# A change to a kernel

A Trainium2 kernel in raw Bass. Each change is traced through the code before it is run; then its result is given, and at the end why.

## The inputs

From the reference program:

~~~python
D_MODEL = 2048
BATCH = 1
SEQ = 256
DEPTH = 1
CHUNK = 64
MIX_WIDTH = D_MODEL
CONV_CH = MIX_WIDTH // 2
SSM_CH = MIX_WIDTH - CONV_CH
CONV_WIDTH = 31
SSM_GROUP_WIDTH = 16
SSM_GROUPS = SSM_CH // SSM_GROUP_WIDTH
SSM_STATE = 64
IN_COLS = 2 * CONV_CH + 2 * SSM_CH
N_GROUPS = 4
EXPERTS_PER_GROUP = 8
TOP_K = 2
D_EXPERT = 512
EPS = 1e-6
kernel_name = 'hymba_conformer_s5_hmoe_trunk'
~~~

The reference program's inputs, by name, type and shape:

~~~text
x: float32 [1, 256, 2048]
c: float32 [1, 2048]
w_ada: float32 [1, 2048, 12288]
b_ada: float32 [1, 12288]
norm1_g: float32 [1, 2048]
w_in: float32 [1, 2048, 4096]
conv_w: float32 [1, 31, 1024]
conv_b: float32 [1, 1024]
conv_ln_g: float32 [1, 1024]
conv_ln_b: float32 [1, 1024]
ssm_a_re: float32 [1, 64, 64]
ssm_a_im: float32 [1, 64, 64]
ssm_b_re: float32 [1, 64, 64, 16]
ssm_b_im: float32 [1, 64, 64, 16]
ssm_c_re: float32 [1, 64, 16, 64]
ssm_c_im: float32 [1, 64, 16, 64]
ssm_d: float32 [1, 1024]
ssm_log_dt: float32 [1, 64]
out_norm_conv_g: float32 [1, 1024]
out_norm_ssm_g: float32 [1, 1024]
w_out: float32 [1, 2048, 2048]
norm2_g: float32 [1, 2048]
router_group_w: float32 [1, 2048, 4]
router_group_b: float32 [1, 4]
router_expert_w: float32 [1, 4, 2048, 8]
router_expert_b: float32 [1, 4, 8]
exp_w_gate: float32 [1, 4, 8, 2048, 512]
exp_w_up: float32 [1, 4, 8, 2048, 512]
exp_w_down: float32 [1, 4, 8, 512, 2048]
final_norm_g: float32 [2048]
~~~

## The kernel

This version passes the check below. Parts that the changes do not touch are left out, as marked.

~~~python
import math
from contextlib import ExitStack
import concourse.bass as bass
from concourse import mybir
ALU = mybir.AluOpType
ACT = mybir.ActivationFunctionType
AX = mybir.AxisListType
F32 = mybir.dt.float32
I32 = mybir.dt.int32
U32 = mybir.dt.uint32
P = 128
D = 2048
T = 256
TT = T // P
KD = D // P
CH = 1024
CT_ = CH // P
TAPS = 31
PAD = TAPS - 1
G, HG, S = 64, 16, 64
PAIRS = G // 2
QUADS = PAIRS // 4
HALF = T // 2
NG, NE, F = 4, 8, 512
EXP = NG * NE
SLOTS = 64
BE = 4
NB = EXP // BE
JOBS = (T // SLOTS) * NB
N = 512
EPS = 1e-6
MAGIC = 1.5 * 2.0 ** 23
TWO_PI_DOWN = 6.283185
PI_DOWN = 3.1415925
# ... lines 35 to 37 left out
RING = 12
UNIT = 2048
A_UNITS, B_UNITS, C_UNITS, D_UNITS = 36, 92, 16, 48
SCALE, CHUNK_0, SHIFT = 0, 16, 20
def ring_use(n):
    if n < A_UNITS:
        if CHUNK_0 <= n < SHIFT:
            return 8 + n - CHUNK_0, 0
        n = n - 4 if n >= SHIFT else n
        return n % 8, n // 8
    r, s = divmod(n - A_UNITS, RING)
    return s, r + (4 if s < 8 else 1)
def turn(n):
    if CHUNK_0 <= n < SHIFT:
        return n + KD
    return n - 4 if SHIFT <= n < A_UNITS else n
D_BASE = A_UNITS + B_UNITS + C_UNITS
JOB_ORDER = [(stage, pr, u, x) for pr in range(2) for stage in range(2) for u in range(4) for x in range(2)] + \
    [(2, pr, u, x) for pr in range(2) for u in range(4) for x in range(2)]
STEPS = [(pr, stage, u) for pr in range(2) for stage in range(2) for u in range(4)]
D_USES = [13 if s < 8 else 10 for s in range(RING)]
CHUNKS = [(2048, "u"), (1024, "gate"), (0, "value"), (1536, "gate"), (512, "value"), (2560, "u"),
          (3072, "out_gate"), (3584, "out_gate")]
FIRST_TILE = [0, 0, 0, 4, 4, 4, 0, 4]
U_CHUNKS, VALUE_CHUNKS = (0, 5), (2, 4)
ADA_PARTS = [2, 3, 4, 5]
DRIVE_AT = [4, 5, 7, 8, 24, 26, 28, 30]
READ_AT = [7, 8, 10, 11, 28, 30, 32, 34]
SUM_AT = [25, 27, 29]
SIDE_STEPS = 35
def side_jobs(g):
    return [("drive", q) for q in range(QUADS) if DRIVE_AT[q] == g] + \
        [("read", q) for q in range(QUADS) if READ_AT[q] == g] + \
        [("sum", n) for n in range(3) if SUM_AT[n] == g]
def tile_stored(q):
    return 2 * U_CHUNKS[q // 4] + (q % 4) // 2 + 1
def trunk(nc, a, out):
    ctx = ExitStack()
    with ctx:
        def sb(name, shape, dt=F32):
            return ctx.enter_context(nc.sbuf_tensor(name, shape, dt))
        def sem(name):
            return ctx.enter_context(nc.semaphore(name))
        ring = sb("ring", [P, RING, UNIT])
        KB = 256
        arena = sb("arena", [P, 122 * KB])
        def at(kb, words, parts=P):
            o = int(kb * KB)
            return arena[0:parts, o:o + words]
# ... lines 87 to 114 left out
        gtmp = at(90, 4 * KB).rearrange("p (b n) -> p b n", b=2)
        xT = at(16, 16 * KB).rearrange("p (k t) -> p k t", k=KD)
        x1p = at(32, 16 * KB).rearrange("p (t k q) -> p t k q", t=TT, k=KD)
        acc = x1
        yexp = [at(kb, 8 * KB).rearrange("p (n c) -> p n c", n=4) for kb in (48, 4)]
# ... lines 120 to 122 left out
        onehot = at(0, 2 * KB).rearrange("p (x s) -> p x s", x=TT * BE)
        pick = at(62, 2 * KB).rearrange("p (t s) -> p t s", t=TT)
        wpick = at(64, 2 * KB).rearrange("p (t s) -> p t s", t=TT)
        junk = at(2, 2 * KB)
# ... lines 127 to 134 left out
        g2 = sb("g2", [P, KD])
        mod = sb("mod", [P, 6, KD])
        bada = sb("bada", [P, 4, KD])
        own = sb("own", [P, 32])
# ... lines 139 to 158 left out
        def small(shape, dt_=F32, parts=P):
            words = math.prod(shape)
            v = arena[0:parts, place[0]:place[0] + words]
            place[0] += words
            if dt_ != F32:
                v = v.bitcast(dt_)
            if len(shape) == 2:
                v = v.rearrange("p (a b) -> p a b", a=shape[0])
            if len(shape) == 3:
                v = v.rearrange("p (a b c) -> p a b c", a=shape[0], b=shape[1])
            return v
        before = small([P])
# ... lines 171 to 202 left out
        ps = ctx.enter_context(nc.psum_tensor("ps", [P, 8, N], F32))
        ab_dram = nc.dram_tensor("scale_shift_scratch", [2, D], F32, kind="Internal").ap()
        gate_dram = nc.dram_tensor("gate_scratch", [2, D], F32, kind="Internal").ap()
# ... lines 206 to 316 left out
        wpicks_ready = sem("weighted_picks_ready")
        gathered = sem("tokens_gathered")
        tok_even = sem("tokens_even_stored")
        tok_odd = sem("tokens_odd_stored")
        picks_turned = sem("picks_turned")
        scatter_ready = sem("scatter_ready")
# ... lines 323 to 343 left out
        def col(v):
            return v.rearrange("(p k) -> p k", k=KD)
        B_LIST, PART_END = [], []
        ada = 0
        for g in range(4, 32):
            if g > 4:
                B_LIST.append((g, "in", g // 4, g % 4))
            for _ in range(3 if g < 20 and g % 2 else 2):
                B_LIST.append((g, "ada", ada // KD, ada % KD))
                ada += 1
# ... lines 354 to 358 left out
        C_ORDER = [(n, q) for n in range(3) for q in (0, 1)] + [(n, q) for n in range(3) for q in (2, 3)] \
            + [(3, q) for q in range(4)]
        OUT_BANKS = [(0, 1), (4, 5), (2, 3), (0, 1)]
# ... lines 362 to 368 left out
            def start(n, s, dst, src):
                if s in last_user:
                    sp.wait_ge(consumed, turn(last_user[s]) + 1)
                last_user[s] = n
                sp.dma_start(dst, src).then_inc(landed[s], 16)
            def w_in_unit(n, chunk, k):
                s, _u = ring_use(n)
                c0 = CHUNKS[chunk][0]
                start(n, s, ring[:, s, :].rearrange("p (k n) -> p k n", k=4), w_in[:, 4 * k:4 * k + 4, c0:c0 + N])
# ... lines 378 to 404 left out
            def job_units(j, e0):
                for m, (stage, pr, u, x) in enumerate(JOB_ORDER):
                    s = m % RING
                    e = e0 + (2 * pr + x)
                    sp.wait_ge(consumed, j * D_UNITS + (D_BASE + m - RING + 1))
                    if stage < 2:
                        w = (w_gate, w_up)[stage]
                        src = w[bass.ds(e, 1), :, u * UNIT:(u + 1) * UNIT].rearrange("e p n -> (e p) n")
                    else:
                        src = w_down[bass.ds(e, 1), u * P:(u + 1) * P, :].rearrange("e p n -> (e p) n")
                    sp.dma_start(ring[:, s, :], src).then_inc(landed[s], 16)
# ... lines 416 to 430 left out
        def _(pe):
            mm = nc.tensor.matmul
            def tr(dst, src, k):
                return nc.tensor.transpose(dst, src, ident[0:k, 0:k])
            def ada_unit(n, bank, k):
                s, u = ring_use(n)
                pe.wait_ge(landed[s], 16 * (u + 1))
                for j in range(4):
                    last = mm(ps[32 * j:32 * j + 32, bank, :], ccol[:, k:k + 1].to_broadcast([P, 32]), ring[:, s, j * N:(j + 1) * N],
                              start=(k == 0), stop=(k == KD - 1), skip_group_check=True)
                return last
            def turn_x(b):
                for k in (2 * b, 2 * b + 1):
                    for t in range(TT):
                        pe.wait_ge(x_normed, t + 1)
                        if b >= 4:
                            pe.wait_ge(x_stored, b - 3)
                        o = (k % 2) * T + t * P
                        last = tr(ps[:, 4 + b % 4, o:o + P], xr[:, t, k:D:KD], P)
                last.then_inc(x_turned, 1)
            def chunk_unit(n, it, u):
                s, use = ring_use(n)
                pe.wait_ge(landed[s], 16 * (use + 1))
                for kk in range(4):
# ... lines 455 to 459 left out
                    for j in range(4):
                        if k == 0 and it > 0 and j % 2 == 0:
                            pe.wait_ge(chunk_stored, 2 * it - 1 + j // 2)
                        last = mm(ps[:, j // 2, (j % 2) * T:(j % 2 + 1) * T],
                                  ring[:, s, kk * N + j * P:kk * N + (j + 1) * P], hT[:, k, :],
                                  start=(k == 0 and j % 2 == 0), stop=(k == KD - 1), skip_group_check=True)
                return last
            pe.wait_ge(c_silu, 1)
# ... lines 468 to 527 left out
            for i in range(4):
                s, _u = ring_use(CHUNK_0 + i)
                for j in range(4):
                    k = 4 * i + j
                    last = mm(ps[32 * j:32 * j + 32, 3, :], mod[:, 0, k:k + 1].to_broadcast([P, 32]),
                              ring[:, s, j * N:(j + 1) * N], start=(i == 0), stop=(i == 3), skip_group_check=True)
                last.then_inc(consumed, 1)
            pe.drain().then_inc(shift_rows, 1)
            pe.wait_ge(shift_rows_kept, 1)
            for j in range(4):
                last = mm(ps[:, 3, j:j + 1], modrow[:, j * P:(j + 1) * P], thirty_second, start=True, stop=True)
            last.then_inc(shift_columns, 1)
            def channel_sum(n):
                pe.wait_ge(sum_consts, 1)
                pe.wait_ge(reduced, n + 1)
                if n < 3:
                    pe.wait_ge(side_stored, sum(g < SUM_AT[n] for g in READ_AT))
                    if n:
                        pe.wait_ge(sum_kept, n)
                else:
                    pe.wait_ge(drive_read, QUADS)
                mm(ps[:, 3 if n < 3 else 7, 0:T], mean_w, csum, start=True, stop=True).then_inc(sums, 1)
            def side(g):
                for job, q in side_jobs(g):
                    if job == "drive":
# ... lines 553 to 556 left out
                        for c in range(2):
                            for r in range(4):
                                rr = slice(32 * r, 32 * r + 32)
                                last = mm(ps[:, 4 + r, c * T:(c + 1) * T], driveT[rr, c, q, :], uT[rr, q, :],
                                          start=True, stop=True)
                        last.then_inc(drive_done, 1)
                    elif job == "read":
# ... lines 564 to 569 left out
                        b = q % 2
                        mm(ps[:, 3, 0:T], skip[:, :], uT[:, q, :], start=True, stop=False, skip_group_check=True)
                        for c, w, x in ((0, 0, 0), (0, 1, 1), (1, 0, 1), (1, 1, 0)):
                            for r in range(4):
                                last = mm(ps[32 * r:32 * r + 32, 3, 0:T], readT[:, c, q, 32 * r:32 * r + 32],
                                          rot[:, b, w, r, x * T:(x + 1) * T], start=False,
                                          stop=(c == 1 and w == 1), skip_group_check=True)
                        last.then_inc(side_done, 1)
                    else:
                        channel_sum(q)
            for g in range(4, 32):
                for m, (step, kind, i, k) in enumerate(B_LIST):
# ... lines 582 to 588 left out
                    else:
                        if k == 0 and i:
                            pe.wait_ge(ada_copied, i)
                        if k == 0 and i == 0:
                            pe.wait_ge(shift_ready, 1)
                        ada_unit(n, 2, k).then_inc(consumed, 1)
# ... lines 595 to 598 left out
            def out_units(ms):
                for m in ms:
# ... lines 601 to 613 left out
                    for kk in range(4):
                        for t in range(TT):
                            if m == 12 and kk == 0:
                                pe.wait_ge(x1_ready, t + 1)
                            first = q == 0 and kk == 0
                            end = q == 3 and kk == 3
                            last = mm(ps[:, OUT_BANKS[c][t], :], src[:, k0 + kk, t * P:(t + 1) * P],
                                      ring[:, s, kk * N:(kk + 1) * N], start=first, stop=end, skip_group_check=True)
                    last.then_inc(consumed, 1)
                    if q == 3:
# ... lines 624 to 637 left out
            def logits(n):
                for k in range(4 * n, 4 * n + 4):
                    if k < 14:
                        pe.wait_ge(x1_kept, k // 2 + 1)
                    else:
                        pe.wait_ge(x1_last_kept, 1)
                    last = mm(ps[0:NG + EXP, 4, 0:T], wr[:, k, :], x1T[:, k, :], start=(k == 0), stop=(k == KD - 1),
                              skip_group_check=True)
                return last
            out_units([0])
            side(33)
            out_units([1])
            side(34)
            out_units([2, 3])
            channel_sum(3)
            out_units([4])
            pe.wait_ge(ab_landed, 16)
            tr(ps[:, 6, 0:2 * KD], ab_rows, 2 * KD).then_inc(ab_turned, 1)
            out_units(range(5, 10))
            turn_x1(0)
            out_units([10, 11])
            turn_x1(1)
            out_units([12, 13])
            turn_x1(2)
            pe.wait_ge(weights_ready, 1)
            pe.wait_ge(token_consts, 1)
            mm(ps[:, 5, 0:NG + EXP], ones, wrbs, start=True, stop=True).then_inc(lbias_done, 1)
            logits(0)
            logits(1)
            out_units([14, 15])
            logits(2)
            turn_x1(3)
            logits(3).then_inc(logits_done, 1)
            pe.wait_ge(logits_biased, 1)
            for t in range(TT):
                last = tr(ps[:, 1, t * 64:t * 64 + NG + EXP], lgT[:, t * P:(t + 1) * P], NG + EXP)
            last.then_inc(logits_turned, 1)
            pe.wait_ge(sel_ready, 1)
            mm(ps[:, 2, 0:EXP], before, sel[:, 0, 2, :], start=True, stop=True)
            mm(ps[:, 2, EXP:2 * EXP], before, sel[:, 1, 2, :], start=True, stop=False)
            mm(ps[:, 2, EXP:2 * EXP], ones, sel[:, 0, 2, :], start=False, stop=True)
            mm(ps[:, 2, 2 * EXP:3 * EXP], ones, sel[:, 0, 2, :], start=True, stop=False)
            mm(ps[:, 2, 2 * EXP:3 * EXP], ones, sel[:, 1, 2, :], start=False, stop=True).then_inc(rank_done, 1)
            def gather(j, i):
                if i == 0:
                    pe.wait_ge(picks_ready, j + 1)
                for k in (2 * i, 2 * i + 1):
                    if k >= 2:
                        pe.wait_ge((tok_even, tok_odd)[k % 2], j * 8 + k // 2)
                    for t in range(TT):
                        last = mm(ps[:, 6 + k % 2, 0:T], x1p[:, t, k, :], pick[:, t, :], start=(t == 0), stop=(t == 1))
                    last.then_inc(gathered, 1)
            def weights(j, m):
                for x in range(2):
                    s = (m + x) % RING
                    pe.wait_ge(landed[s], j * 64 + 16 * (D_USES[s] + (m + x) // RING + 1))
            def gate_up(j, i):
                pr, stage, u = STEPS[i]
                if pr == 0 and stage == 0:
                    pe.wait_ge(tok_even, j * 8 + 2 * u + 2)
                    pe.wait_ge(tok_odd, j * 8 + 2 * u + 2)
                if pr == 1 and u == 0:
                    if stage == 0:
                        pe.wait_ge(gate_silu, j * 2 + 1)
                    else:
                        pe.wait_ge(hidden_ready, j * 2 + 1)
                weights(j, 2 * i)
                for kk in range(4):
                    for x in range(2):
                        s = (2 * i + x) % RING
                        k = 4 * u + kk
                        slot = (2 * pr + x) * SLOTS
                        last = mm(ps[64 * x:64 * x + 64, stage, :], xT[:, k, slot:slot + SLOTS],
                                  ring[:, s, kk * N:(kk + 1) * N], start=(k == 0),
                                  stop=(k == KD - 1), skip_group_check=True)
                        if kk == 3:
                            last.then_inc(consumed, 1)
                if u == 3:
                    pe.drain().then_inc((gate_done, up_done)[stage], 1)
            def turn_hidden(j, pr):
                pe.wait_ge(hidden_ready, j * 2 + pr + 1)
                for i in range(4):
                    last = tr(ps[:, 2 - 2 * pr, i * P:(i + 1) * P], hid[:, i * P:(i + 1) * P], P)
                last.then_inc(hidden_turned, 1)
            def turn_picks(j):
                pe.wait_ge(wpicks_ready, j + 1)
                for p2 in range(2):
                    for t in range(TT):
                        last = tr(ps[:, 6 + p2, t * P:(t + 1) * P], wpick[:, t, p2 * P:(p2 + 1) * P], P)
                last.then_inc(picks_turned, 1)
            def down(j, pr, u):
                if u == 0:
                    pe.wait_ge(hidden_stored, j * 2 + pr + 1)
                m = 32 + 8 * pr + 2 * u
                weights(j, m)
                for n in range(4):
                    if u == 0 and pr == 1:
                        pe.wait_ge(down_stored, j * 8 + n + 1)
                    for x in range(2):
                        half = slice(64 * x, 64 * x + 64)
                        last = mm(ps[half, 2 + n, :], hidT[pr][:, u, half],
                                  ring[:, (m + x) % RING, n * N:(n + 1) * N], start=(u == 0), stop=(u == 3),
                                  skip_group_check=True)
                        if n == 3:
                            last.then_inc(consumed, 1)
                    if u == 3:
                        pe.drain().then_inc(down_done, 1)
            def combine(j, m):
                n, t = divmod(m, 2)
                if m == 0:
                    pe.wait_ge(down_stored, j * 8 + 8)
                    pe.wait_ge(scatter_ready, j + 1)
                    pe.wait_ge(tok_even, j * 8 + 16)
                    pe.wait_ge(tok_odd, j * 8 + 16)
                if m >= 2:
                    pe.wait_ge(added, j * 8 + m - 1)
                for pr in range(2):
                    last = mm(ps[:, 6 + t, :], wpickT[:, pr, t * P:(t + 1) * P], yexp[pr][:, n, :],
                              start=(pr == 0), stop=(pr == 1))
                last.then_inc(combined, 1)
            def combine_last(j, i):
                pr, m = divmod(i, 8)
                n, t = divmod(m, 2) if pr == 0 else (m % 4, m // 4)
                if i == 0:
                    pe.wait_ge(scatter_ready, j + 1)
                if pr == 0 and t == 0 or pr == 1 and t == 0:
                    pe.wait_ge(down_stored, j * 8 + 4 * pr + n + 1)
                if i >= 2:
                    pe.wait_ge(added, j * 8 + i - 1)
                mm(ps[:, 6 + i % 2, :], wpickT[:, pr, t * P:(t + 1) * P], yexp[pr][:, n, :],
                   start=True, stop=True).then_inc(combined, 1)
            def job(j):
                for i in range(8):
                    down(j, i // 4, i % 4)
                    if i == 0:
                        turn_hidden(j, 1)
                        pe.wait_ge(scatter_ready, j + 1)
                    gather(j + 1, i)
                for i in range(16):
                    gate_up(j + 1, i)
                    if i < 8:
                        combine(j, i)
                    if i == 8:
                        turn_hidden(j + 1, 0)
                    if i == 9:
                        pe.wait_ge(added, j * 8 + 8)
                        turn_picks(j + 1)
            pe.wait_ge(x1_permuted, 8)
            gather(0, 0)
            gather(0, 1)
            for i in range(16):
                if i < 3:
                    gather(0, 2 * i + 2)
                    gather(0, 2 * i + 3)
                gate_up(0, i)
                if i == 8:
                    turn_hidden(0, 0)
                if i == 9:
                    turn_picks(0)
            with pe.Fori(0, NB - 1) as j:
                job(j)
            pe.wait_ge(jobs_ready, 1)
            j_last = pe.value_load(job_last[0:1, 0:1], min_val=NB - 1, max_val=JOBS - 1)
            with pe.If(j_last > NB - 1):
                with pe.Fori(NB - 1, j_last) as j:
                    job(j)
            for i in range(8):
                down(j_last, i // 4, i % 4)
                if i == 0:
                    turn_hidden(j_last, 1)
                for m in {4: range(0, 3), 5: range(3, 6), 6: range(6, 8)}.get(i, ()):
                    combine_last(j_last, m)
            for m in range(8, 16):
                combine_last(j_last, m)
        @block.scalar
        def _(act):
            A = nc.scalar.activation
            for dst, src in (
                (ldt[:, :], a["ssm_log_dt"][0].rearrange("(r g) -> r g", g=2)),
                (prm[:, 0, :], a["ssm_a_re"][0].rearrange("(r g) s -> r (g s)", g=2)),
                (prm[:, 1, :], a["ssm_a_im"][0].rearrange("(r g) s -> r (g s)", g=2)),
            ):
                act.dma_start(dst, src).then_inc(setup_landed, 16)
            act.wait_ge(c_landed, 16)
            A(ccol[:, :], ccol[:, :], ACT.Silu).then_inc(c_silu, 1)
            for dst, src in (
                (bst[:, 0, :], a["ssm_b_re"][0].rearrange("(r g) s h -> r (g s h)", g=2)),
                (bst[:, 1, :], a["ssm_b_im"][0].rearrange("(r g) s h -> r (g s h)", g=2)),
                (cwst[0:16, :], a["conv_w"][0, 0:16, :]),
                (cwst[16:TAPS, :], a["conv_w"][0, 16:TAPS, :]),
                (cwst[TAPS:TAPS + 1, :], a["conv_b"]),
                (vst[0:8, :], a["conv_ln_g"][0].rearrange("(c p) -> c p", p=P)),
                (vst[8:16, :], a["conv_ln_b"][0].rearrange("(c p) -> c p", p=P)),
                (vst[16:24, :], a["out_norm_conv_g"][0].rearrange("(c p) -> c p", p=P)),
                (vst[24:32, :], a["out_norm_ssm_g"][0].rearrange("(c p) -> c p", p=P)),
                (vst[32:40, :], a["ssm_d"][0].rearrange("(c p) -> c p", p=P)),
            ):
# ... lines 835 to 871 left out
            act.wait_ge(angle_ready, 2)
            A(prm[:, 8, :], prm[:, 9, :], ACT.Sin, scale=-1.0, bias=halfpi[0:32, :]).then_inc(angle_ready, 1)
            def ada_copy(n):
                act.wait_ge(ada_done, n + 3)
                if n:
                    act.wait_ge(columns_ready, n)
                nc.scalar.copy(modrow[:, :], ps[:, 2, :]).then_inc(ada_copied, 1)
            act.wait_ge(phase_ready, 1)
            for b in range(8):
# ... lines 881 to 883 left out
                nc.scalar.copy(dst, ps[:, 4 + b % 4, :]).then_inc(bc_stored, 1)
            A(sinT, cosT, ACT.Sin, scale=TWO_PI_DOWN).then_inc(table_sin, 1)
            A(rot128[:, 1, :], rot128[:, 0, :], ACT.Sin, scale=TWO_PI_DOWN).then_inc(table_sin, 1)
            act.wait_ge(table_sin, 2)
            A(cosT, cosT, ACT.Abs).then_inc(table_abs, 1)
            A(rot128[:, 0, :], rot128[:, 0, :], ACT.Abs).then_inc(table_abs, 1)
            act.wait_ge(table_abs, 2)
            A(cosT, cosT, ACT.Sin, scale=-TWO_PI_DOWN, bias=halfpi[:, :]).then_inc(tables_ready, 1)
            A(rot128[:, 0, :], rot128[:, 0, :], ACT.Sin, scale=-TWO_PI_DOWN, bias=halfpi[:, :]).then_inc(tables_ready, 1)
            act.wait_ge(wr_staged, 1)
            nc.scalar.copy(wr, wr_early).then_inc(wr_ready, 1)
# ... lines 895 to 900 left out
            KIND = {"u": (ACT.Copy, uT), "gate": (ACT.Sigmoid, zT[:, :, PAD:]), "value": (ACT.Copy, vals),
                    "out_gate": (ACT.Sigmoid, sgT)}
            for g in range(SIDE_STEPS):
                it, u = divmod(g, 4)
                if u == 3 and it < 8:
                    act.wait_ge(chunk_done, it + 1)
                    func, dst = KIND[CHUNKS[it][1]]
# ... lines 908 to 911 left out
                    if it == 0:
                        act.wait_ge(shift_kept, 1)
                        for c in range(4):
                            ins = A(uT[:, c, :], ps[:, c // 2, (c % 2) * T:(c % 2 + 1) * T], ACT.Identity,
                                    bias=chunk_shift[:, c:c + 1])
                            if c % 2:
# ... lines 918 to 938 left out
                if g == SUM_AT[1] + 1:
                    act.wait_ge(scaled, 1)
                    for c in range(CT_):
                        A(conv[:, c, :], conv[:, c, :], ACT.Silu, scale=vT[:, 0, c:c + 1],
                          bias=vT[:, 1, c:c + 1]).then_inc(swished, 1)
                    act.wait_ge(swished, CT_)
                    A(sq, conv, ACT.Square).then_inc(squares, 1)
                if g == 14:
                    act.wait_ge(parts_ready, 1)
                    act.dma_start(col(gate_dram[0]), mod[:, 2, :]).then_inc(gate_stored, 16)
                if g == 26:
                    act.wait_ge(parts_ready, 3)
                    for i, part in enumerate((4, 3)):
                        act.dma_start(col(ab_dram[i]), mod[:, part, :]).then_inc(ab_stored, 16)
                if g == 30:
                    act.wait_ge(ab_stored, 32)
# ... lines 955 to 963 left out
            act.wait_ge(parts_ready, 4)
            act.dma_start(col(gate_dram[1]), mod[:, 5, :]).then_inc(gate_stored, 16)
            def turned(n, h):
                act.wait_ge(x1_turned, 2 * n + h + 1)
                nc.scalar.copy(x1T[:, 4 * n + 2 * h:4 * n + 2 * h + 2, :].rearrange("p k t -> p (k t)"),
                               ps[:, 6 + h, :]).then_inc(x1_kept, 1)
            def square_x1(c):
                for t in range(TT):
                    n = 2 * c + t
                    act.wait_ge(x1_ready, n + 1)
                    if n:
                        act.wait_ge(x1_squares, n)
                    A(x1sq, x1[:, t, c * N:(c + 1) * N], ACT.Square,
                      accum_out=ss[:, t * 4 + c:t * 4 + c + 1]).then_inc(x1_squares, 1)
            def permute_x1(c):
                if c == 0:
                    act.wait_ge(sums, 4)
                for t in range(TT):
                    nc.scalar.copy(x1p[:, t, :, 32 * c:32 * c + 32],
                                   x1[:, t, c * N:(c + 1) * N].rearrange("p (q k) -> p k q", k=KD)).then_inc(x1_permuted, 1)
            square_x1(0)
            permute_x1(0)
            square_x1(1)
            permute_x1(1)
            for c in range(3):
                for h in range(2):
                    turned(c, h)
                if c == 0:
                    square_x1(2)
                    permute_x1(2)
            square_x1(3)
            turned(3, 0)
            act.wait_ge(n2_var, 1)
            A(rstd[:, 2:4], rstd[:, 0:2], ACT.Sqrt).then_inc(n2_root, 1)
            permute_x1(3)
            act.wait_ge(logits_done, 1)
            nc.scalar.copy(lgT[:, :], ps[0:NG + EXP, 4, 0:T]).then_inc(logits_biased, 1)
            act.wait_ge(exp_in, 1)
            A(rt[:, :, 0:4], rt[:, :, 0:4], ACT.Exp).then_inc(exp_done, 1)
            act.wait_ge(exp_in, 2)
            A(rt[:, :, 6:7], rt[:, :, 5:6], ACT.Exp).then_inc(exp_done, 1)
            act.wait_ge(gate_stored, 32)
            act.dma_start(gate2, gate_dram[1:2, :].to_broadcast([P, D])).then_inc(gate2_landed, 16)
            act.dma_start(fgain, a["final_norm_g"].rearrange("(o d) -> o d", o=1).to_broadcast([P, D])).then_inc(gain_landed, 16)
            def odd_tokens(j, k):
                act.wait_ge(gathered, j * KD + k + 1)
                A(xT[:, k, :], ps[:, 7, 0:T], ACT.Identity, scale=mod[:, 4, k:k + 1],
                  bias=mod[:, 3, k:k + 1]).then_inc(tok_odd, 1)
            def gate_silus(j, pr):
                act.wait_ge(gate_done, j * 2 + pr + 1)
                A(silu, ps[:, 0, :], ACT.Silu).then_inc(gate_silu, 1)
            def store_hidden(j, pr):
                act.wait_ge(hidden_turned, j * 2 + pr + 1)
                nc.scalar.copy(hidT[pr].rearrange("p j s -> p (j s)"), ps[:, 2 - 2 * pr, :]).then_inc(hidden_stored, 1)
            def job(j):
                store_hidden(j, 1)
                for k in range(1, KD, 2):
                    odd_tokens(j + 1, k)
                gate_silus(j + 1, 0)
                store_hidden(j + 1, 0)
                gate_silus(j + 1, 1)
            for k in range(1, KD, 2):
                odd_tokens(0, k)
            gate_silus(0, 0)
            store_hidden(0, 0)
            gate_silus(0, 1)
            with act.Fori(0, NB - 1) as j:
                job(j)
            act.wait_ge(jobs_ready, 1)
            j_last = act.value_load(job_last[0:1, 0:1], min_val=NB - 1, max_val=JOBS - 1)
            with act.If(j_last > NB - 1):
                with act.Fori(NB - 1, j_last) as j:
                    job(j)
            store_hidden(j_last, 1)
            def final_root(t):
                act.wait_ge(fin_var, t + 1)
                A(rstd[:, 2 + t:3 + t], rstd[:, t:t + 1], ACT.Sqrt).then_inc(fin_root, 1)
            for i in range(8):
                t, n = divmod(i, 4)
                act.wait_ge(added, j_last * 8 + 8 + i + 1)
                if i:
                    act.wait_ge(fin_sq, i)
                A(junk, acc[:, t, n * N:(n + 1) * N], ACT.Square, accum_out=ss[:, t * 4 + n:t * 4 + n + 1]).then_inc(fin_sq, 1)
                if i == 5:
                    final_root(0)
            final_root(1)
        @block.gpsimd
        def _(pool):
            gp_ = nc.gpsimd
            n = [0]
            def link(ins):
                n[0] += 1
                ins.then_inc(pool_order, 1)
                pool.wait_ge(pool_order, n[0])
            link(gp_.memset(ident[:, :], 0.0))
            link(gp_.affine_select(out=ident[:, :], in_=ident[:, :], compare_op=ALU.not_equal, fill=1.0, base=0,
                                   pattern=[[-1, P]], channel_multiplier=1))
            link(gp_.iota(iota_i, pattern=[[1, P]], base=0, channel_multiplier=0))
            link(gp_.iota(part_i, pattern=[[0, 1]], base=0, channel_multiplier=1))
            link(gp_.memset(halfpi[:, :], math.pi / 2))
            link(gp_.memset(thirty_second, 1.0 / 32))
            gp_.memset(eps[:, :], EPS).then_inc(consts_ready, 1)
            gp_.memset(at(114, 8 * KB), 0.0).then_inc(blocks_zero, 1)
            def diagonal(q):
                if q:
                    pool.wait_ge(side_done, q)
                gp_.tensor_scalar(skip[:, :], ident[:, :], vT[:, 4, q:q + 1], None, ALU.mult).then_inc(skip_ready, 1)
            def columns(n):
# ... lines 1072 to 1075 left out
                while w > 1:
                    link(gp_.tensor_tensor(row[:, 0:w, :], row[:, 0:w, :], row[:, w:2 * w, :], ALU.add))
                    w //= 2
                part = mod[:, ADA_PARTS[n], :]
                gp_.tensor_tensor(part, row[:, 0, :], row[:, 1, :], ALU.add).then_inc(columns_ready, 1)
                pool.wait_ge(columns_ready, n + 1)
# ... lines 1082 to 1090 left out
            def z_tiles(h):
                pool.wait_ge(chunk_stored, 2 * VALUE_CHUNKS[h] + 2)
                z = zT[:, 4 * h:4 * h + 4, PAD:]
                return gp_.tensor_tensor(z, z, vals, ALU.mult).then_inc(z_ready, 1)
# ... lines 1095 to 1130 left out
            def row_sums(dst):
                w = JOBS // 2
                while w:
                    link(gp_.tensor_tensor(jm[:, :, 0:w], jm[:, :, 0:w], jm[:, :, w:2 * w], ALU.add))
                    w //= 2
                link(gp_.tensor_copy(dst, jm[:, :, 0]))
# ... lines 1137 to 1151 left out
        def _(dve):
            V = nc.vector
            n = [0]
            def link(ins):
                n[0] += 1
                ins.then_inc(vec_order, 1)
                dve.wait_ge(vec_order, n[0])
# ... lines 1159 to 1177 left out
            def by_group(v):
                return v.rearrange("p (g s) -> p g s", g=2)
# ... lines 1180 to 1211 left out
            def columns(bank, part):
                dve.wait_ge(ada_done, 1 + bank // 2)
                link(V.tensor_tensor(modrow[:, :].rearrange("p (i k) -> p i k", k=KD),
                                     ps[:, bank, :].rearrange("p (i k) -> p i k", k=KD),
                                     own[:, :].unsqueeze(2).to_broadcast([P, 32, KD]), ALU.mult))
                link(V.tensor_reduce(mod[:, part, :], modrow[:, :].rearrange("p (i k) -> p k i", k=KD), AX.X, ALU.add))
            dve.wait_ge(late_landed, 16 * 4)
            columns(0, 1)
            link(V.tensor_tensor(mod[:, 1, :], mod[:, 1, :], bada1[:, 1, :], ALU.add))
            link(V.scalar_tensor_tensor(mod[:, 1, :], mod[:, 1, :], 1.0, g1[:, :], ALU.add, ALU.mult))
            dve.wait_ge(x_stored, 8)
            for k in range(KD):
                V.tensor_scalar(hT[:, k, :], hT[:, k, :], mod[:, 1, k:k + 1], None, ALU.mult).then_inc(scaled_x, 1)
            dve.wait_ge(scaled_x, KD)
            dve.wait_ge(setup_landed, 16 * 15)
            for c in range(2):
                for g in range(2):
                    ins = V.tensor_scalar(cexp[:, c, :, g, :], cst[:, c, :, :], odd[:, g:g + 1], None, ALU.mult)
                    if c == 0 or g == 0:
                        link(ins)
                    else:
# ... lines 1233 to 1242 left out
            for c, (p1, p2, op) in enumerate(((b_re, b_im, ALU.subtract), (b_im, b_re, ALU.add))):
                link(V.tensor_tensor(m1, p1, fr, ALU.mult))
                link(V.tensor_tensor(m2, p2, fi, ALU.mult))
                for g in range(2):
                    half = slice(64 * g, 64 * g + 64)
                    ins = V.tensor_tensor(bdiag[half, c, :, g, :], m1[half], m2[half], op)
                    if c == 1 and g == 1:
                        ins.then_inc(bdiag_ready, 1)
                    else:
# ... lines 1252 to 1259 left out
            columns(2, 0)
            V.tensor_tensor(mod[:, 0, :], mod[:, 0, :], bada1[:, 0, :], ALU.add).then_inc(shift_ready, 1)
            dve.wait_ge(shift_ready, 1)
            dve.wait_ge(shift_rows, 1)
            V.tensor_copy(modrow[:, :], ps[:, 3, :]).then_inc(shift_rows_kept, 1)
            dve.wait_ge(chunk_done, 1)
            for k in range(KD):
                V.tensor_scalar(hT[:, k, :], hT[:, k, :], mod[:, 0, k:k + 1], None, ALU.add).then_inc(h_ready, 1)
                if k == 3:
                    dve.wait_ge(shift_columns, 1)
# ... lines 1270 to 1329 left out
            def over_tiles(v):
                return v.unsqueeze(1).to_broadcast([P, CT_, T])
            def add_tiles(v):
                V.tensor_reduce(csum, v.rearrange("p c t -> p t c"), AX.X, ALU.add).then_inc(reduced, 1)
            def centre():
                dve.wait_ge(sum_kept, 1)
                V.tensor_tensor(conv, conv, over_tiles(stat[:, 0, :]), ALU.subtract).then_inc(centred, 1)
            def add_squares(n):
                dve.wait_ge(squares, n)
                dve.wait_ge(sums, n)
                add_tiles(sq)
            def scale_conv():
                dve.wait_ge(sum_kept, 2)
                dve.wait_ge(centred, 1)
                link(V.reciprocal(stat[:, 1, :], stat[:, 1, :]))
                V.tensor_tensor(conv, conv, over_tiles(stat[:, 1, :]), ALU.mult).then_inc(scaled, 1)
            def norm_conv():
                dve.wait_ge(sum_kept, 3)
                link(V.reciprocal(stat[:, 0, :], stat[:, 0, :]))
                for c in range(CT_):
                    V.scalar_tensor_tensor(conv[:, c, :], conv[:, c, :], vT[:, 2, c:c + 1], stat[:, 0, :], ALU.mult,
                                           ALU.mult).then_inc(yc_ready, 1)
# ... lines 1352 to 1381 left out
            for m in range(8):
                c, t = divmod(m, 2)
                if m == 4:
                    dve.wait_ge(wr_ready, 1)
                    scale, shift = (ab[:, i * KD:(i + 1) * KD].unsqueeze(2).to_broadcast([P, KD, NG + EXP]) for i in range(2))
                    link(V.tensor_tensor(wrb, wr, shift, ALU.mult))
                    link(V.tensor_reduce(wrbs, wrb.rearrange("p k e -> p e k"), AX.X, ALU.add))
                    V.tensor_tensor(wr, wr, scale, ALU.mult).then_inc(weights_ready, 1)
                dve.wait_ge(out_done, c + 1)
                link(V.tensor_tensor(gtmp[:, t, :], ps[:, OUT_BANKS[c][t], :], gate1[:, c * N:(c + 1) * N], ALU.mult))
# ... lines 1392 to 1432 left out
                                        ALU.mult, ALU.add))
            io = iota[:, 0:EXP].unsqueeze(1).to_broadcast([P, TT, EXP])
            for i in range(2):
                link(V.tensor_tensor(sel[:, :, i, :], io, rt[:, :, 8 + i:9 + i].to_broadcast([P, TT, EXP]), ALU.is_equal))
            V.tensor_tensor(sel[:, :, 2, :], sel[:, :, 0, :], sel[:, :, 1, :], ALU.add).then_inc(sel_ready, 1)
            dve.wait_ge(exp_done, 2)
            link(V.tensor_reduce(rt[:, :, 10:11], rt[:, :, 0:4], AX.X, ALU.add))
            link(V.tensor_scalar(rt[:, :, 11:12], rt[:, :, 6:7], 1.0, None, ALU.add))
            link(V.tensor_tensor(rt[:, :, 10:11], rt[:, :, 10:11], rt[:, :, 11:12], ALU.mult))
            link(V.reciprocal(rt[:, :, 12:13], rt[:, :, 10:11]))
            link(V.tensor_tensor(rt[:, :, 13:14], rt[:, :, 12:13], rt[:, :, 6:7], ALU.mult))
            dve.wait_ge(sel_ready, 1)
            for i in range(2):
                link(V.tensor_tensor(sel[:, :, i, :], sel[:, :, i, :], rt[:, :, 12 + i:13 + i].to_broadcast([P, TT, EXP]),
                                     ALU.mult))
            link(V.tensor_tensor(comb[:, :, :], sel[:, :, 0, :], sel[:, :, 1, :], ALU.add))
            dve.wait_ge(rank_done, 1)
            link(V.scalar_tensor_tensor(rank[:, :, :], ps[:, 2, 0:2 * EXP].rearrange("p (t e) -> p t e", t=TT), 1.0,
                                        sel[:, :, 2, :], ALU.add, ALU.mult))
            link(V.tensor_scalar(rank[:, :, :], rank[:, :, :], 1.0, None, ALU.subtract))
            V.tensor_copy(counts, ps[:, 2, 2 * EXP:3 * EXP]).then_inc(counts_ready, 1)
            dve.wait_ge(counts_ready, 1)
            PICK_STEPS = 3
            ranks = rankc.rearrange("p t e -> p (t e)")
            each = [P, TT * BE, SLOTS]
            def picks(j, e0, first_rank):
                if first_rank is None:
                    V.tensor_copy(rankc[:, :, :], rank[:, :, bass.ds(e0, BE)]).then_inc(pick_order, 1)
                else:
                    V.tensor_scalar(rankc[:, :, :], rank[:, :, bass.ds(e0, BE)], first_rank, None,
                                    ALU.subtract).then_inc(pick_order, 1)
                dve.wait_ge(pick_order, j * PICK_STEPS + 1)
                V.tensor_tensor(onehot, iota[:, 0:SLOTS].unsqueeze(1).to_broadcast(each),
                                ranks.unsqueeze(2).to_broadcast(each), ALU.is_equal).then_inc(pick_order, 1)
                dve.wait_ge(pick_order, j * PICK_STEPS + 2)
                V.tensor_tensor(pick, onehot.rearrange("p (t e) s -> p t (e s)", t=TT),
                                rstd[:, 0:2].unsqueeze(2).to_broadcast([P, TT, BE * SLOTS]), ALU.mult).then_inc(picks_ready, 1)
                V.tensor_copy(rankc[:, :, :], comb[:, :, bass.ds(e0, BE)]).then_inc(pick_order, 1)
                dve.wait_ge(pick_order, j * PICK_STEPS + 3)
                V.tensor_tensor(wpick.rearrange("p t (e s) -> p (t e) s", e=BE), onehot,
                                ranks.unsqueeze(2).to_broadcast(each), ALU.mult).then_inc(wpicks_ready, 1)
                dve.wait_ge(wpicks_ready, j + 1)
            def even_tokens(j, i):
                k = 2 * i
                dve.wait_ge(gathered, j * KD + k + 1)
                V.tensor_scalar(xT[:, k, :], ps[:, 6, 0:T], mod[:, 4, k:k + 1],
                                mod[:, 3, k:k + 1], ALU.mult, ALU.add).then_inc(tok_even, 1)
            def store_down(j, pr):
                for n in range(4):
                    dve.wait_ge(down_done, j * 8 + 4 * pr + n + 1)
                    V.tensor_tensor(yexp[pr][:, n, :], ps[:, 2 + n, :], gate2[:, n * N:(n + 1) * N],
                                    ALU.mult).then_inc(down_stored, 1)
            def hidden(j, pr):
                dve.wait_ge(up_done, j * 2 + pr + 1)
                dve.wait_ge(gate_silu, j * 2 + pr + 1)
                V.tensor_tensor(hid, silu, ps[:, 1, :], ALU.mult).then_inc(hidden_ready, 1)
            def store_picks(j):
                dve.wait_ge(picks_turned, j + 1)
                V.tensor_copy(wpickT[:, 0, :], ps[:, 6, 0:T]).then_inc(scatter_half, 1)
                V.tensor_copy(wpickT[:, 1, :], ps[:, 7, 0:T]).then_inc(scatter_ready, 1)
            def add(j, i, n, t, bank):
                cc = slice(n * N, (n + 1) * N)
                dve.wait_ge(combined, j * 8 + i + 1)
                V.tensor_tensor(acc[:, t, cc], acc[:, t, cc], ps[:, bank, :], ALU.add).then_inc(added, 1)
            def job(j, next_picks):
                for i in range(8):
                    if i % 4 == 3:
                        store_down(j, i // 4)
                    even_tokens(j + 1, i)
                for m in range(8):
                    add(j, m, m // 2, m % 2, 6 + m % 2)
                dve.wait_ge(added, j * 8 + 8)
                hidden(j + 1, 0)
                store_picks(j + 1)
                next_picks()
                hidden(j + 1, 1)
            def listed_picks(j):
                e0 = dve.value_load(jobi[0:1, bass.ds(j, 1)], min_val=0, max_val=EXP - BE)
                dve.wait_ge(tok_odd, j * 8)
                picks(j, e0, jobtab[:, 1, bass.ds(j, 1)])
            def counted_picks(j):
                dve.wait_ge(tok_odd, j * 8)
                picks(j, j * BE, None)
            picks(0, 0, None)
            dve.wait_ge(gate2_landed, 16)
            for i in range(8):
                even_tokens(0, i)
            hidden(0, 0)
            store_picks(0)
            counted_picks(1)
            hidden(0, 1)
            with dve.Fori(0, NB - 2) as j:
                job(j, lambda: counted_picks(j + 2))
            def first_listed():
                dve.wait_ge(jobs_ready, 1)
                e0 = dve.value_load(jobi[0:1, NB:NB + 1], min_val=0, max_val=EXP - BE)
                dve.wait_ge(tok_odd, NB * 8)
                picks(NB, e0, jobtab[:, 1, NB:NB + 1])
            job(NB - 2, first_listed)
            j_last = dve.value_load(job_last[0:1, 0:1], min_val=NB - 1, max_val=JOBS - 1)
            with dve.If(j_last > NB - 1):
                with dve.Fori(NB - 1, j_last) as j:
                    job(j, lambda: listed_picks(j + 2))
            def final_var(t):
                dve.wait_ge(fin_sq, 4 * t + 4)
                link(V.tensor_reduce(rstd[:, t:t + 1], ss[:, 4 * t:4 * t + 4], AX.X, ALU.add))
                V.tensor_scalar(rstd[:, t:t + 1], rstd[:, t:t + 1], 1.0 / D, EPS, ALU.mult, ALU.add).then_inc(fin_var, 1)
            def final_rows(t):
                dve.wait_ge(fin_root, t + 1)
                link(V.reciprocal(rstd[:, t:t + 1], rstd[:, 2 + t:3 + t]))
                for h in range(2):
                    cc = slice(h * D // 2, (h + 1) * D // 2)
                    V.scalar_tensor_tensor(acc[:, t, cc], acc[:, t, cc], rstd[:, t:t + 1], fgain[:, cc], ALU.mult,
                                           ALU.mult).then_inc(fin_out, 1)
# ... lines 1547 to 1560 left out
NAMES = ["x", "c", "w_ada", "b_ada", "norm1_g", "w_in", "conv_w", "conv_b", "conv_ln_g", "conv_ln_b", "ssm_a_re",
# ... lines 1562 to 1564 left out
def kernel(**inputs):
# ... lines 1566 to 1570 left out
    for name in NAMES:
        arr = np.ascontiguousarray(inputs[name])
        arrays[f"in_{name}"] = arr
        aps[name] = nc.dram_tensor(f"in_{name}", arr.shape, mybir.dt.from_np(arr.dtype), kind="ExternalInput").ap()
    out = nc.dram_tensor("out_x", [1, T, D], F32, kind="ExternalOutput").ap()
# ... lines 1576 to 1579 left out
~~~

## The check

Each version is built for the chip and then run in the instruction-level simulator with its race detector on. The run must end, and the outputs must be finite and agree with the reference within bounds. A version can fail by a data race, a semaphore race, a deadlock, NaN or inf, wrong values, a read of memory that it has not written, or a refusal by the build. The simulator fills memory that was never written with NaN and refuses most reads of bytes that still belong to an earlier tile.

## Change 1, to the kernel above

~~~diff
--- before.py
+++ after.py
@@ -681,11 +681,12 @@
             def gather(j, i):
                 if i == 0:
                     pe.wait_ge(picks_ready, j + 1)
-                for k in (2 * i, 2 * i + 1):
-                    if k >= 2:
-                        pe.wait_ge((tok_even, tok_odd)[k % 2], j * 8 + k // 2)
+                for k in range(4 * i, 4 * i + 4):
+                    if k >= 4:
+                        pe.wait_ge((tok_even, tok_odd)[k % 2], j * 8 + k // 2 - 1)
                     for t in range(TT):
-                        last = mm(ps[:, 6 + k % 2, 0:T], x1p[:, t, k, :], pick[:, t, :], start=(t == 0), stop=(t == 1))
+                        last = mm(ps[:, 6 + k // 2 % 2, k % 2 * T:k % 2 * T + T], x1p[:, t, k, :], pick[:, t, :],
+                                  start=(t == 0 and k % 2 == 0), stop=(t == 1), skip_group_check=True)
                     last.then_inc(gathered, 1)
             def weights(j, m):
                 for x in range(2):
@@ -772,10 +773,12 @@
                     if i == 0:
                         turn_hidden(j, 1)
                         pe.wait_ge(scatter_ready, j + 1)
-                    gather(j + 1, i)
+                    if i % 2:
+                        gather(j + 1, i // 2)
                 for i in range(16):
                     gate_up(j + 1, i)
-                    if i < 8:
+                    if i < 8 and i % 2:
+                        combine(j, i - 1)
                         combine(j, i)
                     if i == 8:
                         turn_hidden(j + 1, 0)
@@ -784,11 +787,9 @@
                         turn_picks(j + 1)
             pe.wait_ge(x1_permuted, 8)
             gather(0, 0)
-            gather(0, 1)
             for i in range(16):
                 if i < 3:
-                    gather(0, 2 * i + 2)
-                    gather(0, 2 * i + 3)
+                    gather(0, i + 1)
                 gate_up(0, i)
                 if i == 8:
                     turn_hidden(0, 0)
@@ -1007,7 +1008,7 @@
             act.dma_start(fgain, a["final_norm_g"].rearrange("(o d) -> o d", o=1).to_broadcast([P, D])).then_inc(gain_landed, 16)
             def odd_tokens(j, k):
                 act.wait_ge(gathered, j * KD + k + 1)
-                A(xT[:, k, :], ps[:, 7, 0:T], ACT.Identity, scale=mod[:, 4, k:k + 1],
+                A(xT[:, k, :], ps[:, 6 + k // 2 % 2, T:2 * T], ACT.Identity, scale=mod[:, 4, k:k + 1],
                   bias=mod[:, 3, k:k + 1]).then_inc(tok_odd, 1)
             def gate_silus(j, pr):
                 act.wait_ge(gate_done, j * 2 + pr + 1)
@@ -1475,7 +1476,7 @@
             def even_tokens(j, i):
                 k = 2 * i
                 dve.wait_ge(gathered, j * KD + k + 1)
-                V.tensor_scalar(xT[:, k, :], ps[:, 6, 0:T], mod[:, 4, k:k + 1],
+                V.tensor_scalar(xT[:, k, :], ps[:, 6 + k // 2 % 2, 0:T], mod[:, 4, k:k + 1],
                                 mod[:, 3, k:k + 1], ALU.mult, ALU.add).then_inc(tok_even, 1)
             def store_down(j, pr):
                 for n in range(4):
@@ -1496,7 +1497,7 @@
                 V.tensor_tensor(acc[:, t, cc], acc[:, t, cc], ps[:, bank, :], ALU.add).then_inc(added, 1)
             def job(j, next_picks):
                 for i in range(8):
-                    if i % 4 == 3:
+                    if i % 4 == 2:
                         store_down(j, i // 4)
                     even_tokens(j + 1, i)
                 for m in range(8):
~~~

### Trace

1. The hunks in order.
- `gather`: four k per call; k lands in bank `6 + k // 2 % 2`, columns `k % 2 * T` onward; wait only for `k >= 4`, at `j * 8 + k // 2 - 1` on `tok_even`/`tok_odd`; `start` only for even k, t = 0.
- TensorE `job`: `gather(j + 1, i // 2)` at odd i; `combine` in pairs at odd i.
- Prologue: `gather(0, 0)`, then `gather(0, i + 1)` for i < 3.
- `odd_tokens` (ScalarE): reads `ps[:, 6 + k // 2 % 2, T:2 * T]`.
- `even_tokens` (VectorE): reads `ps[:, 6 + k // 2 % 2, 0:T]`.
- VectorE `job`: `store_down` at `i % 4 == 2`.

2. New layout, T = 256, 512 fp32 per bank, all 128 partitions.
- k = 0: bank 6, columns 0:256, read by VectorE.
- k = 1: bank 6, 256:512, read by ScalarE.
- k = 2: bank 7, 0:256, VectorE.
- k = 3: bank 7, 256:512, ScalarE.
- k = 4, 5: bank 6 again. k = 14, 15: `7 % 2 = 1`, bank 7.
Every slice is in bounds, fp32, within one bank. Readers and writer use the same bank and column formula. Before the change bank 6 had only VectorE as token reader and bank 7 only ScalarE; now each bank has both.

3. Counts. Four calls of four k give 16 `gathered` increments per job, matching `j * KD + k + 1`. `tok_even` and `tok_odd` still gain 8 per job. No constant disagrees.

4. Accumulation flags: does odd k without `start` add onto stale data? Even k at t = 0 has `start=True`. By the Trainium skill, "PSUM — Partial Sum Buffer", that clears the written-bits of the whole bank on the quadrants written, here all four. Even k, t = 1 accumulates on columns 0:256. Odd k, t = 0 finds columns 256:512 clear and overwrites; t = 1 accumulates. Matmuls run in program order and the next `start` in this bank is k + 4. The values come out right.

5. Reuse of own columns. k = 4 waits `tok_even >= j*8 + 1`, the read of k = 0. k = 5 waits `tok_odd >= j*8 + 1`, the read of k = 1. k = 15 waits `tok_odd >= j*8 + 6`, the sixth odd read, k = 11. Each k waits for the reader of k − 4, the previous holder of the same bytes. Byte-level overwrite is closed.

6. Is the bank as a whole kept to one engine at a time? First trip, `gather(0, 0)`:
- k = 0: two matmuls into bank 6, 0:256, then `last.then_inc(gathered, 1)` gives 1.
- `even_tokens(0, 0)`: `dve.wait_ge(gathered, 1)` passes, and VectorE reads `ps[:, 6, 0:T]`.
- k = 1: `if k >= 4` is false, so TensorE issues two matmuls into bank 6, 256:512 with no wait.
Nothing orders the VectorE read of k = 0 against the TensorE write of k = 1. VectorE's only other gate is `dve.wait_ge(gate2_landed, 16)`, a ScalarE-issued DMA that does not depend on k = 1. The same skill page states that a TensorE write and a VectorE read on one bank and quadrant collide even at disjoint columns, with an error status and wrong read data, and that guarding must be by bank and quadrant, not by address. This is an unordered pair in bank 6.

7. The same pair recurs.
- k = 2 read by VectorE (`gathered >= 3`) against the k = 3 write in bank 7.
- `odd_tokens(0, 1)` waits `gathered >= 2` and reads bank 6 on ScalarE while `even_tokens(0, 0)` may still be reading bank 6; the page counts read against read between these two engines as a collision.
- k = 4 waits only on `tok_even >= 1`, so its write into bank 6, 0:256 is unordered against ScalarE's read of k = 1 in bank 6, 256:512; the `tok_odd >= 1` wait arrives one k later.
- k = 5 writes bank 6 while VectorE reads k = 4. The last call repeats it with k = 14, 15 in bank 7.
In the old code k waited for the reader of k − 2, the only reader of that bank, so none of these pairs existed.

8. Deadlock in the prologue? `gate_up(0, i)` for i < 4 needs `tok_even` and `tok_odd` at `2*u + 2`. i = 0 needs 2 (k = 0..3), issued earlier. i = 2 needs 6 (k up to 11), with `gather(0, 3)` already issued; i = 3 needs 8, all 16 issued. The gather waits need only earlier k. It runs through.

9. Deadlock in `job(j)`? TensorE order: down 0, down 1, gather 0 (k 0..3), down 2, down 3, gather 1 (k 4..7), down 4, down 5, gather 2, down 6, down 7, gather 3. VectorE order: even k = 0, 2; `store_down(j, 0)`; k = 4, 6, 8, 10; `store_down(j, 1)`; k = 12, 14.
- `store_down(j, 0)` needs `down_done` up to `j*8 + 4`, from down 3, which waits on no token read.
- gather 1 needs the reads of k = 0..3, all ahead of that store.
- down 4 needs `down_stored` up to `j*8 + 4`, supplied by that store.
- gather 2 needs reads of k = 4..7; `store_down(j, 1)` needs down 7; gather 3 needs reads of k = 8..11, ahead of that store.
- ScalarE: `store_hidden(j, 1)` follows `turn_hidden(j, 1)` at i = 0, before the odd reads; down 4 gets `hidden_stored >= j*2 + 2`.
No cycle forms.

10. First gather of a job against earlier users of banks 6 and 7. `turn_picks` output is read by `store_picks`; `scatter_ready` is incremented on the bank 7 copy, the later of two VectorE reads, and `pe.wait_ge(scatter_ready, j + 1)` at i = 0 precedes the gather at i = 1. For the prologue, k = 0..3 already wrote both banks in the old code; the new columns 256:512 were last read in `turned` (ScalarE, before the exp steps that lead to `picks_ready`) and in left-out lines of `turn_x1` and VectorE, which are not guessed at.

11. Paired `combine`. m = 0 waits `tok_even` and `tok_odd` at `j*8 + 16`, all token reads of job j + 1, which covers both banks for m = 0 and m = 1. m ≥ 2 waits `added >= j*8 + m - 1`, the add of m − 2 from the same bank `6 + t`. `add` needs only `combined`, issued earlier. Each bank alternates writer and single reader as before.

12. Weighing. Flags, counts, byte-level reuse and liveness all hold, so with address-only ordering the values would be right. The fault found is the shared bank: step 6 gives an unordered TensorE write and VectorE read in bank 6 on the first gather, with more such pairs in step 7, and no semaphore orders them on any schedule. The forecast is a data race reported as a PSUM bank conflict at the first gather; a pass remains possible only if the detector judges by bytes alone.

Verdict before the run: it fails with a data race (chance of passing: 30 in 100).

### Result

The version failed with a data race.

~~~text
PsumBankConflict: PSUM bank conflict (core 0): DVE READ(ps) and the earlier PE WRITE(ps) both use PSUM bank 6, partitions 0-31, and nothing orders them: the earlier instruction is PE instruction #1454 and engine DVE is only synchronized with PE instructions through #1452.
Prior Instruction I-2897 :  PE Matmult out=[dt.float32@ps_set+3328:[[4096, 128], [1, 256]]] in=[dt.float32@arena_set+16128:[[31232, 128], [1, 256]], dt.float32@arena_set+10368:[[31232, 128], [1, 128]]] start_tensor_calc=False stop_tensor_calc=True tile_size=(128, 128) tile_position=(0, 0)  update:S[tokens_gathered]++1
Current Instruction I-6057 : DVE TensorScalarPtr wait:S[tokens_gathered]>=1 out=[dt.float32@arena_set+4096:[[31232, 128], [1, 256]]] in=[dt.float32@ps_set+3072:[[4096, 128], [1, 256]], dt.float32@mod_set+64:[[96, 128], [1, 1]], dt.float32@mod_set+48:[[96, 128], [1, 1]]] op0=AluOpType.mult reverse0=False op1=AluOpType.add reverse1=False apply_transpose=False is_tensor_scalar_addr=False is_scalar_tensor_tensor=False is_tensor_tensor_scan=False negate_second_output=False  update:S[tokens_even_stored]++1
~~~

## Trying a fix

Step 6 found this: DVE I-6057 reads bank 6 from `ps_set+3072` after `tokens_gathered>=1`, synchronized only through PE #1452, while PE #1454, I-2897, writes k = 1 at +3328. A repair needs one reading engine per bank, reads after both halves, and overwrites after both reads, curing step 7 too.

~~~diff
--- before.py
+++ after.py
@@ -683,9 +683,9 @@
                     pe.wait_ge(picks_ready, j + 1)
                 for k in range(4 * i, 4 * i + 4):
-                    if k >= 4:
-                        pe.wait_ge((tok_even, tok_odd)[k % 2], j * 8 + k // 2 - 1)
+                    if k >= 4 and k % 4 < 2:
+                        pe.wait_ge((tok_even, tok_odd)[k % 2], j * 8 + k // 2)
                     for t in range(TT):
-                        last = mm(ps[:, 6 + k // 2 % 2, k % 2 * T:k % 2 * T + T], x1p[:, t, k, :], pick[:, t, :],
-                                  start=(t == 0 and k % 2 == 0), stop=(t == 1), skip_group_check=True)
+                        last = mm(ps[:, 6 + k % 2, k // 2 % 2 * T:k // 2 % 2 * T + T], x1p[:, t, k, :], pick[:, t, :],
+                                  start=(t == 0 and k % 4 < 2), stop=(t == 1), skip_group_check=True)
                     last.then_inc(gathered, 1)
             def weights(j, m):
@@ -1008,6 +1008,6 @@
             act.dma_start(fgain, a["final_norm_g"].rearrange("(o d) -> o d", o=1).to_broadcast([P, D])).then_inc(gain_landed, 16)
             def odd_tokens(j, k):
-                act.wait_ge(gathered, j * KD + k + 1)
-                A(xT[:, k, :], ps[:, 6 + k // 2 % 2, T:2 * T], ACT.Identity, scale=mod[:, 4, k:k + 1],
+                act.wait_ge(gathered, j * KD + k // 4 * 4 + 4)
+                A(xT[:, k, :], ps[:, 7, k // 2 % 2 * T:k // 2 % 2 * T + T], ACT.Identity, scale=mod[:, 4, k:k + 1],
                   bias=mod[:, 3, k:k + 1]).then_inc(tok_odd, 1)
             def gate_silus(j, pr):
@@ -1476,6 +1476,6 @@
             def even_tokens(j, i):
                 k = 2 * i
-                dve.wait_ge(gathered, j * KD + k + 1)
-                V.tensor_scalar(xT[:, k, :], ps[:, 6 + k // 2 % 2, 0:T], mod[:, 4, k:k + 1],
+                dve.wait_ge(gathered, j * KD + k // 4 * 4 + 3)
+                V.tensor_scalar(xT[:, k, :], ps[:, 6, k // 2 % 2 * T:k // 2 % 2 * T + T], mod[:, 4, k:k + 1],
                                 mod[:, 3, k:k + 1], ALU.mult, ALU.add).then_inc(tok_even, 1)
             def store_down(j, pr):
~~~

Bank 6 serves only VectorE and bank 7 only ScalarE. Reads wait for the second half's count, 3 or 4 per call; each next call waits for both old reads. The first `start` clears the bank and the second half overwrites. Later waits could deadlock, yet gather 2 needs four even reads, whose `store_down(j, 0)` needs only down 3, and gather 3 needs six, before `store_down(j, 1)`. A fault in hidden lines remains a small risk. Chance of passing: 90 in 100.

The patched version passed the check.

The run confirms the new placement, waits and `start` flags together, under the simulator's bank check and not on a chip. The patch cures the fault and keeps four k per call. It gives up overlapping the read of a bank's first half with the write of its second. The forecast's "Bank 6 serves only VectorE and bank 7 only ScalarE" holds for token reads alone: `turned` reads bank 6 on ScalarE, and `add` reads bank 7 on VectorE. Its "A repair needs one reading engine per bank, reads after both halves" is stricter than the rule: two engines may use one bank if semaphores order their accesses, and a read of the first half may also come first if the write of the second half waits for it.

## Why change 1 failed

The rule comes from the Trainium skill, "PSUM — Partial Sum Buffer": two engines must be kept apart per bank and quadrant, even at disjoint columns. In the original kernel, waiting for a k's own increment sufficed: odd k went to bank 7, and k = 2 waited on `tok_even`. A run on a chip would go wrong whenever the accesses overlap: that page reports status 1004 and wrong read data (not run).

The trace in hindsight. Step 6 decided it, naming the reported pair. Its "only other gate is `dve.wait_ge(gate2_landed, 16)`" is false: `picks(0, 0, None)` also waits on `pick_order` and `wpicks_ready`. None of these follows k = 1, so the finding stands.

The message settles step 12's doubt: the detector judges by bank, not by bytes alone. The further pairs of step 7 are not named in the message; the patched version has none of them. Its `start` moves to `k % 4 < 2` but relies on the rule of step 4, that the second half overwrites cleared columns, and the pass supports that rule in the simulator.

Step 10 rested partly on left-out lines, and it is wrong to list `turn_x1` among the readers of those columns: `turn_x1` runs on TensorE, which cannot read PSUM.

To carry over. When a change packs two matmul outputs into one PSUM bank on the same quadrants, check every pair of accesses there by different engines. Each read must wait for the writes before it, and each later write must wait for that read, whichever columns they touch. Two engines must not read the bank unordered, and the refill must wait for all its reads.
